# A change to a kernel

A Trainium2 kernel in Tile. Each change is traced through the code before it is run; then its result is given, and at the end why.

## The inputs

From the reference program:

~~~python
D_MODEL = 1024
BATCH = 1
SEQ = 256
DEPTH = 2
DEC_BATCH = 8
DEC_SEQ = 4
PAST_LEN = 2048
PAGE_SIZE = 128
RET_HEADS = 4
RET_DK = D_MODEL // 8
RET_DV = D_MODEL // 4
RET_QK = RET_HEADS * RET_DK
RET_V = RET_HEADS * RET_DV
HG_HEADS = 8
HG_DK = D_MODEL // HG_HEADS
HG_DV = D_MODEL // HG_HEADS
HG_W = HG_HEADS * HG_DK
LRU_W = D_MODEL
LRU_BLOCKS = 8
LRU_BD = LRU_W // LRU_BLOCKS
CONV_W = 4
LRU_C = 8.0
N_BRANCH = 3
FFN_HIDDEN = 2816
CHUNK = 64
ROPE_BASE = 10000.0
EPS = 1e-6
IN_SPLITS = (RET_QK, RET_QK, RET_V, RET_V, HG_W, HG_W, HG_W, HG_W, LRU_W, LRU_W, N_BRANCH * D_MODEL)
IN_WIDTH = sum(IN_SPLITS)
kernel_name = "hybrid_retention_hgrn2_rglru_decode_step"
_first_inputs = setup_inputs
_narrow_inputs = setup_inputs
~~~

The reference program's inputs, by name, type and shape:

~~~text
x_prompt: float32 [1, 256, 1024]
x_sample: float32 [8, 4, 1024]
state_ret: float32 [2, 8, 4, 128, 256]
state_hgrn: float32 [2, 8, 8, 128, 128]
state_lru: float32 [2, 8, 1024]
state_conv: float32 [2, 8, 3, 1024]
ffn1_norm: float32 [2, 1024]
ffn1_w_gate: float32 [2, 1024, 2816]
ffn1_w_up: float32 [2, 1024, 2816]
ffn1_w_down: float32 [2, 2816, 1024]
mix_norm: float32 [2, 1024]
w_in: float32 [2, 1024, 12288]
merge_bias: float32 [2, 3, 1024]
w_ret_o: float32 [2, 1024, 1024]
hgrn_lb_logits: float32 [2, 1024]
hgrn_norm: float32 [2, 1024]
w_hgrn_o: float32 [2, 1024, 1024]
conv_w: float32 [2, 4, 1024]
conv_b: float32 [2, 1024]
lru_w_a: float32 [2, 8, 128, 128]
lru_b_a: float32 [2, 1024]
lru_w_x: float32 [2, 8, 128, 128]
lru_b_x: float32 [2, 1024]
lru_lambda: float32 [2, 1024]
w_lru_o: float32 [2, 1024, 1024]
w_mix_out: float32 [2, 1024, 1024]
ffn2_norm: float32 [2, 1024]
ffn2_w_gate: float32 [2, 1024, 2816]
ffn2_w_up: float32 [2, 1024, 2816]
ffn2_w_down: float32 [2, 2816, 1024]
final_norm: float32 [1024]
~~~

## The kernel

This version passes the check below.

~~~python
import math
from contextlib import ExitStack
import numpy as np
import concourse.bacc as _bacc
import concourse.bass as bass
import concourse.tile as _tile
from concourse import mybir
from concourse._compat import with_exitstack
from concourse.bass_utils import run_bass_kernel_spmd as _run
F32 = mybir.dt.float32
F32R = mybir.dt.float32r
U32 = mybir.dt.uint32
AF = mybir.ActivationFunctionType
ALU = mybir.AluOpType
PSUM = bass.MemoryType.PSUM
P = 128
DEPTH = 2
D = 1024
NC = D // P
TP = 256
NB = 8
DS = 4
TS = NB * DS
T = TP + TS
FFN = 2816
NF = FFN // P
RH = 4
HH = 8
PAST = 2048
EPS = 1e-6
LP = 3 + TP + NB * (3 + DS)
LY = LP - 3
LS = 3 + TP
WB = 13
MAXACT = 3
LOOK = 2
NRAW = 5
EVAC = 200
DOWN = ((0, 8), (8, 15), (15, 22))
LEVELS = (1, 2, 4, 8, 16, 32, 64)
C_QR, C_KR, C_VR, C_GR = 0, 4, 8, 16
C_QH, C_FH, C_IH, C_GH = 24, 32, 40, 48
C_XL, C_GL, C_GATE = 56, 64, 72
PLAN = (
    ["H0", "X0", "X1", "X2", "X3", "H1", "X4", "X5", "X6", "X7", "H2", "R0", "H3"]
    + [f"GL{n}" for n in range(NC)] + ["H4"]
    + [f"T2{n}" for n in range(NC)] + ["H5"]
    + [f"OL{n}" for n in range(NC)]
    + ["H6", "R1", "H7", "R2", "R3"]
    + [f"GH{n}" for n in range(NC)] + [f"T1{n}" for n in range(NC)] + [f"OH{n}" for n in range(NC)]
    + [f"GR{n}" for n in range(NC)] + [f"T0{n}" for n in range(NC)] + [f"OR{n}" for n in range(NC)]
    + [f"OM{n}" for n in range(NC)]
)
def units_of(item):
    kind, n = item[:-1], int(item[-1])
    if kind == "H":
        return [("in", C_FH + n), ("in", C_QH + n), ("in", C_IH + n)]
    if kind == "R":
        return [("in", C_QR + n), ("in", C_KR + n), ("in", C_VR + 2 * n), ("in", C_VR + 2 * n + 1)]
    base = {"X": C_XL, "GL": C_GL, "GH": C_GH, "GR": C_GR,
            "T0": C_GATE, "T1": C_GATE + 8, "T2": C_GATE + 16}
    if kind in base:
        return [("in", base[kind] + n)]
    return [({"OL": "lru", "OH": "hgrn", "OR": "ret", "OM": "mix"}[kind], n)]
ORDER = [u for item in PLAN for u in units_of(item)]
PARAMS = {}
NPAR = 0
for _nm, _n in (
    ("ffn1_norm", 8), ("mix_norm", 8), ("ffn2_norm", 8), ("merge_bias", 24),
    ("hgrn_lb_logits", 8), ("hgrn_norm", 8), ("conv_w", 32), ("conv_b", 8),
    ("lru_b_a", 8), ("lru_b_x", 8), ("lru_lambda", 8),
):
    for _l in range(DEPTH):
        PARAMS[_nm, _l] = NPAR
        NPAR += _n
PARAMS["final_norm"] = NPAR
NPAR += 8
@with_exitstack
def tile_hybrid(ctx: ExitStack, tc, i, o):
    nc = tc.nc
    cp = ctx.enter_context(tc.tile_pool(name="cp", bufs=1))
    wrp = ctx.enter_context(tc.tile_pool(name="wrp", bufs=5))
    wsp = ctx.enter_context(tc.tile_pool(name="wsp", bufs=3))
    slp = ctx.enter_context(tc.tile_pool(name="slp", bufs=56))
    smp = ctx.enter_context(tc.tile_pool(name="smp", bufs=2))
    pacc = ctx.enter_context(tc.tile_pool(name="pacc", bufs=3, space=PSUM))
    pmix = ctx.enter_context(tc.tile_pool(name="pmix", bufs=5, space=PSUM))
    sets = {AF.Sigmoid: 2, AF.Sqrt: 3, AF.Exp: 6, AF.Ln: 6, AF.Silu: 18, AF.Gelu_apprx_tanh: 11, AF.Tanh: 0}
    groups = {"set": None, "cur": [], "prev": []}
    def order(ins):
        for p in groups["prev"]:
            tc.add_manual_dep(ins, p.name, mybir.DependencyInfo(
                mybir.DependencyClass.NoSync, mybir.DependencyReason.DATA), reason="table order")
        groups["cur"].append(ins)
    def act(out, src, func, table=None, **kw):
        s = sets.get(func) if table is None else table
        if s is not None and s != groups["set"]:
            groups["prev"], groups["cur"], groups["set"] = groups["cur"], [], s
            if s == 6:
                ld = nc.scalar.preload_act_table_set("natural_log_exp_and_others").ins
                order(ld)
                groups["prev"], groups["cur"] = [ld], []
        r = nc.scalar.activation(out, src, func, **kw)
        if s is not None:
            order(r.ins)
        return r
    tt = nc.vector.tensor_tensor
    stt = nc.vector.scalar_tensor_tensor
    mm = nc.tensor.matmul
    uid = [0]
    def nm(s):
        uid[0] += 1
        return f"{s}_{uid[0]}"
    def chunks(dt=F32, n=NC, w=T):
        return [slp.tile([P, LP], dt, tag="chunk", name=nm("chunk"))[:, :w] for _ in range(n)]
    def small(shape, dt=F32, tag="z", bufs=2):
        return smp.tile(shape, dt, tag=tag, name=nm(tag), bufs=bufs)
    def mixps():
        return pmix.tile([P, 512], F32, tag="mix", name=nm("mix"))
    def accps():
        return pacc.tile([P, 512], F32, tag="acc", name=nm("acc"))
    x = cp.tile([P, NC, T], F32, name="x")
    par = cp.tile([P, NPAR], F32, name="par")
    nc.sync.dma_start(par, i["params"])
    for n in range(0, NC, 2):
        nc.sync.dma_start(x[:, n : n + 2, :], i["x"][:, n : n + 2, :])
    consts = {}
    def const(name, shape, dt=F32):
        t = cp.tile(list(shape), dt, name="c_" + name)
        nc.gpsimd.dma_start(t, i[name])
        consts[name] = t
        return t
    ones = cp.tile([P, P], F32, name="ones")
    nc.vector.memset(ones, 1.0)
    eps = cp.tile([P, 1], F32, name="eps")
    nc.vector.memset(eps, EPS)
    onec = cp.tile([P, 1], F32, name="onec")
    nc.vector.memset(onec, 1.0)
    dsamp = const("dsamp", (TS, RH, TS))
    lmask = const("lmask", (P, 5, 64))
    ident = const("ident", (P, P))
    qdec = const("qdec", (P, RH, TS))
    kdec = const("kdec", (P, RH, 2))
    kdecs = const("kdecs", (96, RH))
    bmask = const("bmask", (96, NB))
    fold = const("fold", (64, TS))
    qms = []
    for j in range(1):
        qm = cp.tile([P, NB * 68], F32R, name=f"qm{j}")
        nc.gpsimd.memset(qm.bitcast(F32), 0.0)
        qms.append(qm)
    qmi = [0]
    def pcol(name, l=None, n=0, w=1):
        c = PARAMS[(name, l)] if l is not None else PARAMS[name]
        return par[:, c + n : c + n + w]
    stream = []
    for l in range(DEPTH):
        for w in (1, 2):
            if w == 2:
                stream += [(i["wmx"][l, j], NC) for j in range(len(ORDER))]
            stream += [(i[f"wgu{w}"][l, m, u], NC) for m in range(NF) for u in range(2)]
            for m in range(NC):
                for k0, k1 in DOWN:
                    stream.append((i[f"wd{w}"][l, m, :, k0 * P : k1 * P], k1 - k0))
    pos = {"load": 0, "split": 0}
    raws, splits = [], []
    def split(raw, n, pool, tags, bufs):
        hi = pool.tile([P, n, P], F32R, tag=tags[0], name=nm(tags[0]), bufs=bufs)
        lo = pool.tile([P, n, P], F32R, tag=tags[1], name=nm(tags[1]), bufs=bufs)
        act(hi, raw, AF.Copy)
        tt(lo, raw, hi.bitcast(F32), ALU.subtract)
        return hi, lo
    def next_w():
        while pos["split"] < len(stream) and len(splits) <= LOOK:
            while pos["load"] < len(stream) and len(raws) < NRAW:
                src, n = stream[pos["load"]]
                pos["load"] += 1
                raw = wrp.tile([P, NC * P], F32, tag="wr", name=nm("wr"))
                nc.sync.dma_start(raw[:, : n * P], src)
                raws.append((raw, n))
            raw, n = raws.pop(0)
            pos["split"] += 1
            wh = wsp.tile([P, NC, P], F32R, tag="wh", name=nm("wh"))
            wl = wsp.tile([P, NC, P], F32R, tag="wl", name=nm("wl"))
            rv = raw[:, : n * P].rearrange("p (k c) -> p k c", k=n)
            act(wh[:, :n, :], rv, AF.Copy)
            tt(wl[:, :n, :], rv, wh[:, :n, :].bitcast(F32), ALU.subtract)
            splits.append((wh, wl))
        return splits.pop(0)
    def gemm(ps, wh, wl, n, xh, xl, k0, first, last):
        for k in range(n):
            st = first and k == 0
            sp = last and k == n - 1
            mm(ps, wh[:, k, :], xh[k0 + k], start=st, stop=False)
            mm(ps, wh[:, k, :], xl[k0 + k], start=False, stop=False)
            mm(ps, wl[:, k, :], xh[k0 + k], start=False, stop=sp)
    def evac():
        return tc.high_priority(offset=EVAC)
    def post_x(n, gname, l, nx):
        xh, xl, ss = nx
        g = pcol(gname, l, n)
        act(xh[n], x[:, n, :], AF.Copy, scale=g)
        stt(xl[n], x[:, n, :], g, xh[n].bitcast(F32), op0=ALU.mult, op1=ALU.subtract)
        sum_sq(n, ss)
    def sum_sq(n, ss):
        if n == 0:
            act(ss, x[:, n, :], AF.Square)
        else:
            sq = small([P, T], tag="w", bufs=WB)
            act(sq, x[:, n, :], AF.Square)
            tt(ss, ss, sq, ALU.add)
    def new_norm():
        return chunks(F32R), chunks(F32R), small([P, T], tag="ss", bufs=2)
    def rstd_from(ps, scale, tag="w"):
        r = small([P, T], tag=tag, bufs=WB if tag == "w" else 2)
        act(r, ps, AF.Sqrt, bias=eps, scale=scale)
        nc.vector.reciprocal(r, r)
        return r
    def norm_rstd(ss):
        ps = accps()
        mm(ps[:, :T], ones, ss, start=True, stop=True)
        return rstd_from(ps[:, :T], 1.0 / D, tag="rstd")
    par2 = cp.tile([P, 6, 16], F32, name="par2")
    lam = pcol("lru_lambda", 0, 0, 16)
    ll0 = pcol("hgrn_lb_logits", 0, 0, 8)
    ll1 = pcol("hgrn_lb_logits", 1, 0, 8)
    act(par2[:, 0, :], lam, AF.Abs)
    act(par2[:, 0, :], par2[:, 0, :], AF.Exp, scale=-1.0)
    act(par2[:, 0, :], par2[:, 0, :], AF.Ln, bias=onec)
    nc.vector.tensor_scalar(par2[:, 1, :], lam, -1.0, 0.0, ALU.mult, ALU.max)
    tt(par2[:, 0, :], par2[:, 0, :], par2[:, 1, :], ALU.add)
    nc.vector.tensor_scalar(par2[:, 1, :], par2[:, 0, :], 8.0, None, ALU.mult)
    nc.vector.tensor_scalar(par2[:, 0, :], par2[:, 0, :], -8.0, None, ALU.mult)
    negc, posc = par2[:, 0, :], par2[:, 1, :]
    e0, e1, mx = par2[:, 2, :8], par2[:, 2, 8:], par2[:, 3, :8]
    tt(mx, ll0, ll1, ALU.max)
    tt(e0, ll0, mx, ALU.subtract)
    tt(e1, ll1, mx, ALU.subtract)
    act(par2[:, 2, :], par2[:, 2, :], AF.Exp)
    tt(mx, e0, e1, ALU.add)
    nc.vector.reciprocal(mx, mx)
    tt(e0, e0, mx, ALU.mult)
    tt(e1, e1, mx, ALU.mult)
    lb, oml = par2[:, 4, :8], par2[:, 4, 8:]
    tt(lb, e0, e1, ALU.add)
    tt(lb, lb, e0, ALU.subtract)
    nc.vector.tensor_scalar(oml, lb, -1.0, 1.0, ALU.mult, ALU.add)
    def ffn(l, which, nx, next_norm):
        xh, xl, ss = nx
        rstd = norm_rstd(ss)
        hh, hl = chunks(F32R, NF), chunks(F32R, NF)
        for m in range(NF):
            pg, pu = accps(), accps()
            for u, ps in ((0, pg), (1, pu)):
                wh, wl = next_w()
                gemm(ps[:, :T], wh, wl, NC, xh, xl, 0, True, True)
            with evac():
                zg = small([P, T], tag="z", bufs=4)
                tt(zg, pg[:, :T], rstd, ALU.mult)
                act(zg, zg, AF.Silu)
                zu = small([P, T], tag="z", bufs=4)
                tt(zu, pu[:, :T], rstd, ALU.mult)
                tt(zu, zu, zg, ALU.mult)
                hi, lo = hh[m], hl[m]
                act(hi, zu, AF.Copy)
                tt(lo, zu, hi.bitcast(F32), ALU.subtract)
            pump()
        ny = next_norm()
        for m in range(NC):
            ps = accps()
            for k0, k1 in DOWN:
                wh, wl = next_w()
                for kk in range(k0, k1):
                    a, b, j = hh[kk], hl[kk], kk - k0
                    mm(ps[:, :T], wh[:, j, :], a, start=kk == 0, stop=False)
                    mm(ps[:, :T], wh[:, j, :], b, start=False, stop=False)
                    mm(ps[:, :T], wl[:, j, :], a, start=False, stop=kk == NF - 1)
            with evac():
                stt(x[:, m, :], ps[:, :T], 0.5, x[:, m, :], op0=ALU.mult, op1=ALU.add)
                next_post(m, ny)
            pump()
        return ny
    state = {}
    active, queue, done = [], [], set()
    def start(gen, weight):
        if weight:
            queue.append([gen, weight])
        else:
            active.append([gen, 0])
    def pump():
        while queue and sum(a[1] for a in active) + queue[0][1] <= MAXACT:
            active.append(queue.pop(0))
        for a in list(active):
            try:
                next(a[0])
            except StopIteration:
                active.remove(a)
    def until(key):
        while key not in done:
            assert active or queue
            pump()
    def next_post(m, ny):
        gname, l = state["next"]
        if gname is None:
            sum_sq(m, ny[2])
        else:
            post_x(m, gname, l, ny)
    def mixer(l, nx):
        xh, xl, ss = nx
        rstd = norm_rstd(ss)
        seq = iter(ORDER)
        def unit(kind, idx, a, b):
            assert next(seq) == (kind, idx)
            wh, wl = next_w()
            ps = accps()
            gemm(ps[:, :T], wh, wl, NC, a, b, 0, True, True)
            return ps[:, :T]
        src = {"a": xh, "b": xl, "n": 0}
        na, nb = chunks(F32R), chunks(F32R)
        def renorm():
            for n in range(NC):
                w = small([P, T], tag="w", bufs=WB)
                stt(w, x[:, n, :], pcol("mix_norm", l, n), rstd, op0=ALU.mult, op1=ALU.mult)
                put_y(w, na, nb, n)
                if n % 3 == 2:
                    yield
        def unit_in(c):
            if src["n"] == 4:
                src["a"], src["b"] = na, nb
            src["n"] += 1
            return unit("in", c, src["a"], src["b"])
        def normed():
            return src["n"] > 4
        def zin(c):
            ps = unit_in(c)
            if normed():
                return ps
            with evac():
                z = small([P, T], tag="z", bufs=4)
                tt(z, ps, rstd, ALU.mult)
            return z
        def zsb(c):
            z = zin(c)
            if normed():
                t = small([P, T], tag="z", bufs=4)
                with evac():
                    act(t, z, AF.Copy)
                return t
            return z
        def put_y(y, yh, yl, n):
            act(yh[n], y, AF.Copy)
            tt(yl[n], y, yh[n].bitcast(F32), ALU.subtract)
        def seqs(a):
            return a.rearrange("p (b t) -> p b t", t=7)
        xx = chunks(F32, NC, LP)
        xcw = chunks(F32, NC, LP)
        xc = [a[:, :LY] for a in xcw]
        rr = chunks(F32, NC, LY)
        ii = chunks(F32, NC, LY)
        h0 = small([P, NC, NB], tag="h0", bufs=1)
        nc.gpsimd.dma_start(h0, i["state_lru"][l])
        cv0 = small([P, NC, NB, 3], tag="cv0", bufs=1)
        nc.gpsimd.dma_start(cv0, i["state_conv"][l])
        cr = small([P, T], tag="cr", bufs=1)
        sr = small([P, T], tag="sr", bufs=1)
        nc.gpsimd.dma_start(cr, i["cosc"])
        nc.gpsimd.dma_start(sr, i["sinc"])
        cvo = small([P, NC, 1 + NB, 3], tag="cvo", bufs=1)
        def lru_in(n):
            xn, xcn = xx[n], xc[n]
            xs = seqs(xn[:, LS:])
            lw = small([P, 2, P], tag="lw")
            nc.gpsimd.dma_start(lw, i["lru_w"][l, n])
            nc.gpsimd.memset(xn[:, 0:3], 0.0)
            nc.gpsimd.tensor_copy(xs[:, :, 0:3], cv0[:, n])
            ps = unit_in(C_XL + n)
            psv = ps[:, TP:].rearrange("p (b t) -> p b t", t=DS)
            with evac():
                if normed():
                    act(xn[:, 3:LS], ps[:, :TP], AF.Copy)
                    act(xs[:, :, 3:7], psv, AF.Copy)
                else:
                    tt(xn[:, 3:LS], ps[:, :TP], rstd[:, :TP], ALU.mult)
                    tt(xs[:, :, 3:7], psv, rstd[:, TP:].rearrange("p (b t) -> p b t", t=DS), ALU.mult)
            nc.gpsimd.tensor_copy(cvo[:, n, 0, :], xn[:, TP:LS])
            nc.gpsimd.tensor_copy(cvo[:, n, 1:, :], xs[:, :, 4:7])
            cw = PARAMS["conv_w", l]
            act(xcn, xn[:, 0:LY], AF.Identity, scale=par[:, cw + n : cw + n + 1], bias=pcol("conv_b", l, n))
            for t in range(1, 4):
                stt(xcn, xn[:, t : t + LY], par[:, cw + 8 * t + n : cw + 8 * t + n + 1], xcn,
                    op0=ALU.mult, op1=ALU.add)
            start(lru_gates(n, lw), weight=0)
            pump()
        def lru_gates(n, lw):
            yield
            for wi, dst, bias in ((0, rr, "lru_b_a"), (1, ii, "lru_b_x")):
                pl = mixps()
                mm(pl[:, :LY], lw[:, wi, :], xc[n], start=True, stop=True)
                act(dst[n], pl[:, :LY], AF.Sigmoid, bias=pcol(bias, l, n))
            tt(ii[n], ii[n], xc[n], ALU.mult)
        aa = [a[:, :LY] for a in xx]
        hs = xc
        lro = small([P, NC, 1 + NB], tag="lro", bufs=1)
        def lru_scan():
            yield
            yield
            nc.sync.dma_start(o["conv"][l], cvo)
            for n in range(NC):
                c = l * 8 + n
                act(aa[n], rr[n], AF.Exp, table=0, scale=negc[:, c : c + 1])
                act(rr[n], rr[n], AF.Tanh, scale=posc[:, c : c + 1])
            for n in range(NC):
                act(xc[n], aa[n], AF.Square)
                stt(rr[n], xc[n], 1.0, rr[n], op0=ALU.add, op1=ALU.mult)
                if n % 4 == 3:
                    yield
            yield
            for n in range(NC):
                act(rr[n], rr[n], AF.Sqrt)
            yield
            for n in range(NC):
                tt(ii[n], ii[n], rr[n], ALU.mult)
                nc.gpsimd.memset(aa[n][:, LS - 1 : LY : 7], 0.0)
                nc.gpsimd.tensor_copy(ii[n][:, LS - 1 : LY : 7], h0[:, n])
                nc.vector.tensor_tensor_scan(hs[n], aa[n], ii[n], 0.0, ALU.mult, ALU.add)
                nc.gpsimd.tensor_copy(lro[:, n, 0:1], hs[n][:, TP - 1 : TP])
                nc.gpsimd.tensor_copy(lro[:, n, 1:], hs[n][:, LS + 3 : LY : 7])
                done.add(("hs", l, n))
                if n % 2:
                    yield
            nc.sync.dma_start(o["lru"][l], lro)
        def replicate(z):
            zr = small([P, 96], tag="zrep", bufs=4)
            act(zr.rearrange("p (r t) -> p r t", r=3),
                z[:, TP:].unsqueeze(1).broadcast_to((P, 3, TS)), AF.Copy)
            return zr
        def tokens(z, zr):
            pt = mixps()
            for c in range(2):
                nc.tensor.transpose(pt[:, c * P : (c + 1) * P], z[:, c * P : (c + 1) * P], ident)
            nc.tensor.transpose(pt[:96, 2 * P : 3 * P], zr, ident)
            return pt
        def stack_v(z, zr, vT, vs, v1):
            pt = tokens(z, zr)
            act(vT, pt[:, : 2 * P].rearrange("p (c d) -> p c d", c=2), AF.Copy)
            act(vs, pt[:TS, 2 * P : 3 * P], AF.Copy)
            act(v1, pt[:96, 2 * P : 3 * P], AF.Copy)
            tt(v1[32:64], pt[32:64, 2 * P : 3 * P], v1[32:64].bitcast(F32), ALU.subtract)
        def sample_q(qs):
            qm = qms[0]
            qd = qm.rearrange("p (b c) -> p b c", c=68)
            q3 = qs.rearrange("p (b t) -> p b t", t=DS)
            act(qd[:, :, 0:DS], q3, AF.Copy)
            tt(qd[:, :, TS : TS + DS], q3, qd[:, :, 0:DS].bitcast(F32), ALU.subtract)
        def split_s(st):
            return [split(st[:, 4 * g : 4 * g + 4, :], 4, smp, ("sh", "sl"), 2) for g in range(2)]
        def sample_mm(pq, j, sp, ats, vs):
            qm = qms[0]
            dv = slice(j * P, (j + 1) * P)
            for b in range(NB):
                sh, sl = sp[b // 4]
                qb = qm[:, b * 64 : (b + 1) * 64]
                mm(pq[:64, dv], qb, sh[:, b % 4, :], start=b == 0, stop=False)
                if b == NB - 1:
                    mm(pq[:TS, dv], ats, vs, start=False, stop=False)
                mm(pq[:64, dv], qb, sl[:, b % 4, :], start=False, stop=b == NB - 1)
        def sample_out(pq, w):
            os_ = small([64, 2 * P], tag="os", bufs=2)
            act(os_[:, :w], pq[:64, :w], AF.Copy)
            return os_
        def bmasked(k1):
            km = small([96, NB, P], F32R, tag="km", bufs=1)
            tt(km, k1.bitcast(F32).unsqueeze(1).broadcast_to((96, NB, P)),
               bmask.unsqueeze(2).broadcast_to((96, NB, P)), ALU.mult)
            return km
        oh = chunks()
        def hgrn_head(h, f, k, q, qt, zv, zr):
            vT, vs = vtiles()
            v1 = small([96, P], F32R, tag="v1h", bufs=3)
            st = small([P, NB, P], tag="st", bufs=3)
            nc.gpsimd.dma_start(st, i["state_hgrn"][l, h])
            stack_v(zv, zr, vT, vs, v1)
            pd = mixps()
            for c in range(2):
                b0 = (1 - c) * P
                mm(pd[:, c * P : (c + 1) * P], k[:, b0 : b0 + P], q[:, b0 : b0 + P], start=True, stop=True)
            mm(pd[:TS, TP:T], k[:, TP:], q[:, TP:], start=True, stop=True)
            at = small([P, 3 * P], tag="at", bufs=2)
            ats = small([TS, TS], tag="ats", bufs=3)
            tt(at[:, : 2 * P].rearrange("p (c x) -> p c x", c=2), pd[:, : 2 * P].rearrange("p (c x) -> p c x", c=2),
               ident.unsqueeze(1).broadcast_to((P, 2, P)), ALU.mult)
            tt(ats, pd[:TS, TP:T], ident[:TS, :TS], ALU.mult)
            tot = f
            tots = small([P, T], tag="w", bufs=WB)
            toff = 0
            for li, hw in enumerate(LEVELS):
                if hw > 1:
                    yield
                if hw == 2 * DS:
                    pq = mixps()
                    sample_mm(pq, 0, sp, ats, vs)
                    os_ = sample_out(pq, P)
                w = T if hw < DS else TP
                pl = mixps()
                for c in range(2):
                    if hw >= 32:
                        break
                    b0 = (1 - c) * P
                    rv = qt[:, b0 : b0 + P].rearrange("p (n u j) -> p n u j", u=2, j=hw)[:, :, 1, :]
                    mm(pl[:, c * 64 : (c + 1) * 64], k[:, b0 : b0 + P], rv, start=True, stop=True)
                if hw >= 32:
                    for s0 in range(0, P, 2 * hw):
                        for c in range(2):
                            b0 = (1 - c) * P + s0
                            mm(pl[s0 : s0 + hw, c * hw : (c + 1) * hw], k[:, b0 : b0 + hw],
                               qt[:, b0 + hw : b0 + 2 * hw], start=True, stop=True)
                        act(at[s0 : s0 + hw, : 2 * P].rearrange("p (c x) -> p c x", c=2)[:, :, s0 + hw : s0 + 2 * hw],
                            pl[s0 : s0 + hw, : 2 * hw].rearrange("p (c x) -> p c x", c=2), AF.Copy)
                else:
                    av = at[:, : 2 * P].rearrange("p (c n u j) -> p c n u j", c=2, u=2, j=hw)[:, :, :, 1, :]
                    mv = lmask[:, li, :].rearrange("p (n j) -> p n j", j=hw).bitcast(U32)
                    nc.vector.copy_predicated(
                        av, mv.unsqueeze(1).broadcast_to((P, 2, 64 // hw, hw)),
                        pl[:, :P].rearrange("p (c n j) -> p c n j", c=2, j=hw))
                if hw < DS:
                    rv = qt[:, TP:].rearrange("p (n u j) -> p n u j", u=2, j=hw)[:, :, 1, :]
                    mm(pl[:TS, P : P + 16], k[:, TP:], rv, start=True, stop=True)
                    av = ats.rearrange("p (n u j) -> p n u j", u=2, j=hw)[:, :, 1, :]
                    nc.vector.copy_predicated(
                        av, lmask[:TS, li, :16].rearrange("p (n j) -> p n j", j=hw).bitcast(U32),
                        pl[:TS, P : P + 16].rearrange("p (n j) -> p n j", j=hw))
                nb = w // (2 * hw)
                tv = tot[:, : 2 * nb].rearrange("p (n u) -> p n u", u=2)
                qv = qt[:, :w].rearrange("p (n u j) -> p n u j", u=2, j=hw)[:, :, 1, :]
                kv = k[:, :w].rearrange("p (n u j) -> p n u j", u=2, j=hw)[:, :, 0, :]
                tt(qv, qv, tv[:, :, 0].unsqueeze(2).broadcast_to((P, nb, hw)), ALU.mult)
                tt(kv, kv, tv[:, :, 1].unsqueeze(2).broadcast_to((P, nb, hw)), ALU.mult)
                nt = tots[:, toff : toff + nb]
                toff += nb
                tt(nt, tv[:, :, 0], tv[:, :, 1], ALU.mult)
                tot = nt
                if hw == 2:
                    tot4 = nt
                    sample_q(qt[:, TP:])
                    sp = split_s(st)
            yield
            pl = mixps()
            mm(pl[:, :P], k[:, :P], qt[:, P : 2 * P], start=True, stop=True)
            act(at[:, 2 * P :], pl[:, :P], AF.Copy)
            nc.vector.tensor_scalar(k[:, :P], k[:, :P], tot[:, 1:2], None, ALU.mult)
            kr = replicate(k)
            yield
            po = mixps()
            mm(po[:, :TP], vT[:, 0, :], at[:, P:], start=True, stop=False)
            mm(po[:, P:TP], vT[:, 1, :], at[:, :P], start=False, stop=True)
            mm(po[:, TP:T], os_[:, :P], fold, start=True, stop=True)
            sq = small([P, T], tag="w", bufs=WB)
            act(sq, po[:, :T], AF.Square)
            act(oh[h], po[:, :T], AF.Copy)
            pt = tokens(k, kr)
            kT = small([P, 2, P], tag="kT")
            act(kT, pt[:, : 2 * P].rearrange("p (c d) -> p c d", c=2), AF.Copy)
            k1 = small([96, P], F32R, tag="k1")
            act(k1, pt[:96, 2 * P : 3 * P], AF.Copy)
            tt(k1[64:96], pt[64:96, 2 * P : 3 * P], k1[64:96].bitcast(F32), ALU.subtract)
            km = bmasked(k1)
            yield
            pr = mixps()
            mm(pr[:, :T], ones, sq, start=True, stop=True)
            r = rstd_from(pr[:, :T], 1.0 / P)
            stt(oh[h], oh[h], pcol("hgrn_norm", l, h), r, op0=ALU.mult, op1=ALU.mult)
            done.add(("oh", l, h))
            pst = mixps()
            for c in range(2):
                mm(pst[:, :P], kT[:, c, :], vT[:, c, :], start=c == 0, stop=c == 1)
            so = small([P, P], tag="so")
            act(so, pst[:, :P], AF.Copy)
            nc.sync.dma_start(o["hgrn_p"][l, h], so)
            for g in range(2):
                yield
                pu = mixps()
                for b in range(4):
                    mm(pu[:, b * P : (b + 1) * P], km[:, 4 * g + b, :], v1, start=True, stop=True)
                for b in range(4):
                    bb = 4 * g + b
                    stt(st[:, bb, :], st[:, bb, :], tot4[:, 64 + bb : 65 + bb], pu[:, b * P : (b + 1) * P],
                        op0=ALU.mult, op1=ALU.add)
            nc.sync.dma_start(o["hgrn_s"][l, h], st)
        def do_h(h):
            while queue:
                pump()
            zf = zin(C_FH + h)
            f = small([P, T], tag="w", bufs=WB)
            k = small([P, T], tag="w", bufs=WB)
            with evac():
                act(f, zf, AF.Sigmoid)
                act(k, zf, AF.Sigmoid, scale=-1.0)
            if l > 0:
                nc.vector.tensor_scalar(f, f, oml[:, h : h + 1], lb[:, h : h + 1], ALU.mult, ALU.add)
                nc.vector.tensor_scalar(k, k, oml[:, h : h + 1], None, ALU.mult)
            pump()
            zq = zin(C_QH + h)
            q = small([P, T], tag="w", bufs=WB)
            with evac():
                act(q, zq, AF.Sigmoid)
                tt(q, q, zq, ALU.mult)
            qt = small([P, T], tag="w", bufs=WB)
            tt(qt, q, f, ALU.mult)
            pump()
            zv = zsb(C_IH + h)
            zr = replicate(zv)
            start(hgrn_head(h, f, k, q, qt, zv, zr), weight=1)
            pump()
        merged = chunks()
        yhl = {br: None for br in range(3)}
        gts = {}
        def outputs(br):
            if yhl[br] is None:
                yhl[br] = (chunks(F32R), chunks(F32R))
            return yhl[br]
        def do_gl(n):
            until(("hs", l, n))
            yh, yl = outputs(2)
            ps = zin(C_GL + n)
            z = small([P, T], tag="z", bufs=4)
            with evac():
                act(z, ps, AF.Gelu_apprx_tanh)
            y = small([P, T], tag="w", bufs=WB)
            tt(y[:, :TP], z[:, :TP], hs[n][:, :TP], ALU.mult)
            hv = seqs(xcw[n][:, LS:])[:, :, :DS]
            tt(y[:, TP:].rearrange("p (b t) -> p b t", t=DS), z[:, TP:].rearrange("p (b t) -> p b t", t=DS),
               hv, ALU.mult)
            put_y(y, yh, yl, n)
        def do_gate(br, n):
            if n == 0:
                gts[br] = chunks()
            g = gts[br][n]
            ps = unit_in(C_GATE + 8 * br + n)
            with evac():
                act(g, ps, AF.Sigmoid, bias=pcol("merge_bias", l, 8 * br + n))
        orr = chunks()
        def rotary(c):
            ps = unit_in(c)
            z = small([P, T], tag="w", bufs=WB)
            with evac():
                t = small([P, T], tag="w", bufs=WB)
                tt(z, ps, cr, ALU.mult)
                tt(t[0:64], ps[64:128], sr[64:128], ALU.mult)
                tt(t[64:128], ps[0:64], sr[0:64], ALU.mult)
            tt(z, z, t, ALU.add)
            return z
        def ret_head(h, q, k, kr, vv, v1):
            sts = []
            for j in range(2):
                st = small([P, NB, P], tag="st", bufs=3)
                nc.gpsimd.dma_start(st, i["state_ret"][l, h, j])
                sts.append(st)
            dm = small([P, TP], tag="dm", bufs=1)
            nc.gpsimd.dma_start(dm, i["dmask"][h])
            qd = small([P, TS], tag="qd")
            tt(qd, q[:, TP:], qdec[:, h, :], ALU.mult)
            sample_q(qd)
            sp = split_s(sts[0])
            yield
            psc = mixps()
            mm(psc[:, :TP], k[:, :P], q[:, :TP], start=True, stop=True)
            mm(psc[:, TP : TP + P], k[:, P : 2 * P], q[:, P : 2 * P], start=True, stop=True)
            mm(psc[:TS, 384 : 384 + TS], k[:, TP:], q[:, TP:], start=True, stop=True)
            at = small([P, 3 * P], tag="at", bufs=2)
            ats = small([TS, TS], tag="ats", bufs=3)
            tt(at[:, :TP], psc[:, :TP], dm, ALU.mult)
            tt(at[:, TP:], psc[:, TP : TP + P], dm[:, :P], ALU.mult)
            tt(ats, psc[:TS, 384 : 384 + TS], dsamp[:, h, :], ALU.mult)
            yield
            pq = mixps()
            sample_mm(pq, 0, sp, ats, vv[0][1])
            sp = split_s(sts[1])
            yield
            sample_mm(pq, 1, sp, ats, vv[1][1])
            os_ = sample_out(pq, 2 * P)
            yield
            sqs = []
            for j in range(2):
                dv = slice(j * P, (j + 1) * P)
                po = mixps()
                mm(po[:, :TP], vv[j][0][:, 0, :], at[:, :TP], start=True, stop=False)
                mm(po[:, P:TP], vv[j][0][:, 1, :], at[:, TP:], start=False, stop=True)
                mm(po[:, TP:T], os_[:, dv], fold, start=True, stop=True)
                sq = small([P, T], tag="w", bufs=WB)
                act(sq, po[:, :T], AF.Square)
                act(orr[2 * h + j], po[:, :T], AF.Copy)
                sqs.append(sq)
            tt(sqs[0], sqs[0], sqs[1], ALU.add)
            yield
            pr = mixps()
            mm(pr[:, :T], ones, sqs[0], start=True, stop=True)
            r = rstd_from(pr[:, :T], 1.0 / (2 * P))
            for j in range(2):
                tt(orr[2 * h + j], orr[2 * h + j], r, ALU.mult)
            done.add(("or", l, h))
            yield
            pt = tokens(k, kr)
            kT = small([P, 2, P], tag="kT")
            for c in range(2):
                act(kT[:, c, :], pt[:, c * P : (c + 1) * P], AF.Copy, scale=kdec[:, h, c : c + 1])
            k1 = small([96, P], F32R, tag="k1")
            act(k1, pt[:96, 2 * P : 3 * P], AF.Copy, scale=kdecs[:, h : h + 1])
            stt(k1[64:96], pt[64:96, 2 * P : 3 * P], kdecs[64:96, h : h + 1], k1[64:96].bitcast(F32),
                op0=ALU.mult, op1=ALU.subtract)
            km = bmasked(k1)
            yield
            pst = mixps()
            for j in range(2):
                for c in range(2):
                    mm(pst[:, j * P : (j + 1) * P], kT[:, c, :], vv[j][0][:, c, :], start=c == 0, stop=c == 1)
            dec4 = math.exp(4.0 * math.log1p(-(2.0 ** (-5.0 - h))))
            for j in range(2):
                so = small([P, P], tag="so")
                act(so, pst[:, j * P : (j + 1) * P], AF.Copy)
                nc.sync.dma_start(o["ret_p"][l, h, j], so)
            for g in range(4):
                yield
                pu = mixps()
                for b in range(2):
                    mm(pu[:, b * TP : (b + 1) * TP], km[:, 2 * g + b, :], v1.rearrange("p j d -> p (j d)"),
                       start=True, stop=True)
                pv = pu.rearrange("p (b j d) -> p b j d", b=2, j=2)
                for j in range(2):
                    sv = sts[j][:, 2 * g : 2 * g + 2, :]
                    stt(sv, sv, dec4, pv[:, :, j, :], op0=ALU.mult, op1=ALU.add)
            for j in range(2):
                nc.sync.dma_start(o["ret_s"][l, h, j], sts[j])
        def do_r(h):
            q = rotary(C_QR + h)
            pump()
            k = rotary(C_KR + h)
            kr = replicate(k)
            pump()
            while queue:
                pump()
            vv = [vtiles() for _ in range(2)]
            v1 = small([96, 2, P], F32R, tag="v1r", bufs=2)
            for j in range(2):
                zv = zsb(C_VR + 2 * h + j)
                zr = replicate(zv)
                start(ret_v(zv, zr, *vv[j], v1[:, j, :]), weight=0)
                pump()
            start(ret_head(h, q, k, kr, vv, v1), weight=2)
        def ret_v(zv, zr, vT, vs, v1):
            yield
            stack_v(zv, zr, vT, vs, v1)
        def vtiles():
            return small([P, 2, P], tag="vT", bufs=5), small([TS, P], tag="vs", bufs=5)
        def do_g(br, cg, oo, n):
            until(("oh", l, n) if br == 1 else ("or", l, n // 2))
            yh, yl = outputs(br)
            ps = zin(cg + n)
            z = small([P, T], tag="z", bufs=4)
            with evac():
                act(z, ps, AF.Silu)
            tt(z, z, oo[n], ALU.mult)
            put_y(z, yh, yl, n)
        mhl = {}
        def do_o(br, kind, n):
            yh, yl = outputs(br)
            ps = unit(kind, n, yh, yl)
            with evac():
                if br == 2:
                    tt(merged[n], ps, gts[br][n], ALU.mult)
                    return
                tm = small([P, T], tag="w", bufs=WB)
                tt(tm, ps, gts[br][n], ALU.mult)
                tt(merged[n], merged[n], tm, ALU.add)
                if br == 0:
                    if n == 0:
                        mhl[0] = (chunks(F32R), chunks(F32R))
                    put_y(merged[n], *mhl[0], n)
        def do_mix(n):
            if n == 0:
                mhl[1] = new_norm()
            ps = unit("mix", n, *mhl[0])
            with evac():
                tt(x[:, n, :], ps, x[:, n, :], ALU.add)
                post_x(n, "ffn2_norm", l, mhl[1])
        run = {
            "H": do_h, "R": do_r, "GL": do_gl, "OM": do_mix,
            "GH": lambda n: do_g(1, C_GH, oh, n), "GR": lambda n: do_g(0, C_GR, orr, n),
            "T0": lambda n: do_gate(0, n), "T1": lambda n: do_gate(1, n), "T2": lambda n: do_gate(2, n),
            "OL": lambda n: do_o(2, "lru", n), "OH": lambda n: do_o(1, "hgrn", n), "OR": lambda n: do_o(0, "ret", n),
        }
        def do_x(n):
            lru_in(n)
            if n == NC - 1:
                start(lru_scan(), weight=0)
        run["X"] = do_x
        start(renorm(), weight=0)
        for item in PLAN:
            run[item[:-1]](int(item[-1]))
            if item[0] not in "HRX":
                pump()
        return mhl[1]
    nx = new_norm()
    for n in range(NC):
        post_x(n, "ffn1_norm", 0, nx)
    for l in range(DEPTH):
        state["next"] = ("mix_norm", l)
        nx = ffn(l, 1, nx, new_norm)
        nx = mixer(l, nx)
        if l + 1 < DEPTH:
            state["next"] = ("ffn1_norm", l + 1)
            nx = ffn(l, 2, nx, new_norm)
        else:
            state["next"] = (None, None)
            nx = ffn(l, 2, nx, lambda: (None, None, small([P, T], tag="ss", bufs=2)))
    while active or queue:
        pump()
    rstd = norm_rstd(nx[2])
    for n in range(NC):
        yo = small([P, T], tag="z", bufs=4)
        stt(yo, x[:, n, :], pcol("final_norm", None, n), rstd, op0=ALU.mult, op1=ALU.mult)
        nc.sync.dma_start(o["y"][:, n, :], yo)
def shape_constants():
    pos = np.concatenate([np.arange(TP), PAST + np.arange(TS) % DS]).astype(np.float32)
    half = P // 2
    inv = np.power(np.float32(10000.0), -np.arange(0, P, 2, dtype=np.float32) / np.float32(P)).astype(np.float32)
    ang = (inv[:, None] * pos[None, :]).astype(np.float32).astype(np.float64)
    cosc = np.concatenate([np.cos(ang), np.cos(ang)], 0)
    sinc = np.concatenate([np.sin(ang), -np.sin(ang)], 0)
    assert half * 2 == P
    lg = np.log1p(-np.exp2(-5.0 - np.arange(RH)))
    scale = P ** -0.5
    s = np.arange(P)[:, None]
    t = np.arange(TP)[None, :]
    dm = [np.where(t >= s, np.exp(g * np.maximum(t - s, 0)) * scale, 0.0) for g in lg]
    dmask = np.stack(dm, 0)
    a = np.arange(TS)
    ok = (a[:, None] // DS == a[None, :] // DS) & (a[None, :] >= a[:, None])
    dsamp = np.stack([np.where(ok, np.exp(g * np.maximum(a[None, :] - a[:, None], 0)) * scale, 0.0) for g in lg], 1)
    qdec = np.broadcast_to(np.stack([np.exp(g * (a % DS + 1.0)) for g in lg], 0)[None], (P, RH, TS))
    tok = np.arange(TP).reshape(2, P)
    kdec = np.stack([np.exp(g * (TP - 1.0 - tok)) * scale for g in lg], 0).transpose(2, 0, 1)
    kdecs = np.stack([np.exp(g * (DS - 1.0 - np.arange(96) % DS)) * scale for g in lg], 1)
    bmask = (np.arange(96)[:, None] % TS // DS == np.arange(NB)[None, :]).astype(np.float32)
    lm = np.zeros((P, 5, 64), np.float32)
    for li, hw in enumerate(LEVELS[:5]):
        c = np.arange(64)
        tt_ = (c // hw) * 2 * hw + hw + c % hw
        sr = np.arange(P)
        m = (sr[:, None] // (2 * hw) == tt_[None, :] // (2 * hw)) & (sr[:, None] % (2 * hw) < hw)
        lm[:, li, :] = m
    ident = np.eye(P)
    fold = (np.arange(64)[:, None] % TS == np.arange(TS)[None, :]).astype(np.float32)
    out = dict(fold=fold, cosc=cosc, sinc=sinc, dmask=dmask, dsamp=dsamp, lmask=lm, ident=ident,
               qdec=qdec, kdec=kdec, kdecs=kdecs, bmask=bmask)
    return {k: np.ascontiguousarray(v, dtype=np.float32) for k, v in out.items()}
def pack(inputs):
    a = {k: np.asarray(v) for k, v in inputs.items()}
    f = {}
    xt = np.concatenate([a["x_prompt"][0], a["x_sample"].reshape(TS, D)], 0)
    f["x"] = xt.T.reshape(NC, P, T).transpose(1, 0, 2)
    for w in (1, 2):
        g = a[f"ffn{w}_w_gate"].reshape(DEPTH, NC, P, NF, P)
        u = a[f"ffn{w}_w_up"].reshape(DEPTH, NC, P, NF, P)
        gu = np.stack([g, u], 0)
        f[f"wgu{w}"] = gu.transpose(1, 4, 0, 3, 2, 5).reshape(DEPTH, NF, 2, P, NC * P)
        d = a[f"ffn{w}_w_down"].reshape(DEPTH, NF, P, NC, P)
        f[f"wd{w}"] = d.transpose(0, 3, 2, 1, 4).reshape(DEPTH, NC, P, NF * P)
    src = {"in": "w_in", "lru": "w_lru_o", "hgrn": "w_hgrn_o", "ret": "w_ret_o", "mix": "w_mix_out"}
    wmx = np.empty((DEPTH, len(ORDER), P, NC, P), a["w_in"].dtype)
    for j, (kind, n) in enumerate(ORDER):
        wmx[:, j] = a[src[kind]][:, :, n * P : (n + 1) * P].reshape(DEPTH, NC, P, P).transpose(0, 2, 1, 3)
    f["wmx"] = wmx.reshape(DEPTH, len(ORDER), P, NC * P)
    par = np.empty((P, NPAR), np.float32)
    for key, c in PARAMS.items():
        v = a[key[0]][key[1]] if isinstance(key, tuple) else a[key]
        v = v.reshape(-1, P).T
        par[:, c : c + v.shape[1]] = v
    f["params"] = par
    f["lru_w"] = np.stack([a["lru_w_a"], a["lru_w_x"]], 3)
    f["state_ret"] = a["state_ret"].reshape(DEPTH, NB, RH, P, 2, P).transpose(0, 2, 4, 3, 1, 5)
    f["state_hgrn"] = a["state_hgrn"].transpose(0, 2, 3, 1, 4)
    f["state_lru"] = a["state_lru"].reshape(DEPTH, NB, NC, P).transpose(0, 3, 2, 1)
    f["state_conv"] = a["state_conv"].reshape(DEPTH, NB, 3, NC, P).transpose(0, 4, 3, 1, 2)
    f.update(shape_constants())
    return {k: np.ascontiguousarray(v) for k, v in f.items()}
OUTS = {
    "y": (P, NC, T),
    "ret_p": (DEPTH, RH, 2, P, P),
    "ret_s": (DEPTH, RH, 2, P, NB, P),
    "hgrn_p": (DEPTH, HH, P, P),
    "hgrn_s": (DEPTH, HH, P, NB, P),
    "lru": (DEPTH, P, NC, 1 + NB),
    "conv": (DEPTH, P, NC, 1 + NB, 3),
}
def unpack(r):
    y = r["y"].transpose(1, 0, 2).reshape(D, T).T
    lru = r["lru"].transpose(0, 3, 2, 1).reshape(DEPTH, 1 + NB, D)
    conv = r["conv"].transpose(0, 3, 4, 2, 1).reshape(DEPTH, 1 + NB, 3, D)
    out = (
        y[:TP].reshape(1, TP, D),
        y[TP:].reshape(NB, DS, D),
        r["ret_p"].transpose(0, 1, 3, 2, 4).reshape(DEPTH, 1, RH, P, 2 * P),
        r["ret_s"].transpose(0, 4, 1, 3, 2, 5).reshape(DEPTH, NB, RH, P, 2 * P),
        r["hgrn_p"].reshape(DEPTH, 1, HH, P, P),
        r["hgrn_s"].transpose(0, 3, 1, 2, 4),
        lru[:, :1],
        lru[:, 1:],
        conv[:, :1],
        conv[:, 1:],
    )
    return tuple(np.ascontiguousarray(v) for v in out)
def kernel(**inputs):
    feed = pack(inputs)
    nc = _bacc.Bacc("TRN2", target_bir_lowering=False, num_devices=1)
    ins = {
        k: nc.dram_tensor("in_" + k, list(v.shape), mybir.dt.from_np(v.dtype), kind="ExternalInput").ap()
        for k, v in feed.items()
    }
    outs = {k: nc.dram_tensor("out_" + k, list(s), F32, kind="ExternalOutput").ap() for k, s in OUTS.items()}
    with _tile.TileContext(nc) as tc:
        tile_hybrid(tc, ins, outs)
    nc.finalize()
    r = _run(nc, [{"in_" + k: v for k, v in feed.items()}], core_ids=[0])
    return unpack({k: np.asarray(r.results[0]["out_" + k]) for k in OUTS})
~~~

## The check

Each version is built for the chip and then run in the instruction-level simulator with its race detector on. The run must end, and the outputs must be finite and agree with the reference within bounds. A version can fail by a data race, a semaphore race, a deadlock, NaN or inf, wrong values, a read of memory that it has not written, or a refusal by the build. The simulator fills memory that was never written with NaN and refuses most reads of bytes that still belong to an earlier tile. Tile gives a tile its slot at its first write; tiles of one tag take their slots in the order in which the code first writes them, while other ready work may be reordered; a deadlock over slots is found when the kernel is built.

## Change 1, to the kernel above

~~~diff
--- before.py
+++ after.py
@@ -213,8 +213,12 @@
         return chunks(F32R), chunks(F32R), small([P, T], tag="ss", bufs=2)
     def rstd_from(ps, scale, tag="w"):
         r = small([P, T], tag=tag, bufs=WB if tag == "w" else 2)
-        act(r, ps, AF.Sqrt, bias=eps, scale=scale)
-        nc.vector.reciprocal(r, r)
+        if tag == "w":
+            act(r, ps, AF.Ln, bias=eps, scale=scale)
+            act(r, r, AF.Exp, scale=-0.5)
+        else:
+            act(r, ps, AF.Sqrt, bias=eps, scale=scale)
+            nc.vector.reciprocal(r, r)
         return r
     def norm_rstd(ss):
         ps = accps()
@@ -247,13 +251,14 @@
     nc.vector.tensor_scalar(oml, lb, -1.0, 1.0, ALU.mult, ALU.add)
     def ffn(l, which, nx, next_norm):
         xh, xl, ss = nx
-        rstd = norm_rstd(ss)
         hh, hl = chunks(F32R, NF), chunks(F32R, NF)
         for m in range(NF):
             pg, pu = accps(), accps()
             for u, ps in ((0, pg), (1, pu)):
                 wh, wl = next_w()
                 gemm(ps[:, :T], wh, wl, NC, xh, xl, 0, True, True)
+            if m == 0:
+                rstd = norm_rstd(ss)
             with evac():
                 zg = small([P, T], tag="z", bufs=4)
                 tt(zg, pg[:, :T], rstd, ALU.mult)
@@ -307,7 +312,6 @@
             post_x(m, gname, l, ny)
     def mixer(l, nx):
         xh, xl, ss = nx
-        rstd = norm_rstd(ss)
         seq = iter(ORDER)
         def unit(kind, idx, a, b):
             assert next(seq) == (kind, idx)
@@ -320,7 +324,7 @@
         def renorm():
             for n in range(NC):
                 w = small([P, T], tag="w", bufs=WB)
-                stt(w, x[:, n, :], pcol("mix_norm", l, n), rstd, op0=ALU.mult, op1=ALU.mult)
+                stt(w, x[:, n, :], pcol("mix_norm", l, n), src["r"], op0=ALU.mult, op1=ALU.mult)
                 put_y(w, na, nb, n)
                 if n % 3 == 2:
                     yield
@@ -328,7 +332,10 @@
             if src["n"] == 4:
                 src["a"], src["b"] = na, nb
             src["n"] += 1
-            return unit("in", c, src["a"], src["b"])
+            ps = unit("in", c, src["a"], src["b"])
+            if src["n"] == 1:
+                src["r"] = norm_rstd(ss)
+            return ps
         def normed():
             return src["n"] > 4
         def zin(c):
@@ -337,7 +344,7 @@
                 return ps
             with evac():
                 z = small([P, T], tag="z", bufs=4)
-                tt(z, ps, rstd, ALU.mult)
+                tt(z, ps, src["r"], ALU.mult)
             return z
         def zsb(c):
             z = zin(c)
@@ -380,8 +387,8 @@
                     act(xn[:, 3:LS], ps[:, :TP], AF.Copy)
                     act(xs[:, :, 3:7], psv, AF.Copy)
                 else:
-                    tt(xn[:, 3:LS], ps[:, :TP], rstd[:, :TP], ALU.mult)
-                    tt(xs[:, :, 3:7], psv, rstd[:, TP:].rearrange("p (b t) -> p b t", t=DS), ALU.mult)
+                    tt(xn[:, 3:LS], ps[:, :TP], src["r"][:, :TP], ALU.mult)
+                    tt(xs[:, :, 3:7], psv, src["r"][:, TP:].rearrange("p (b t) -> p b t", t=DS), ALU.mult)
             nc.gpsimd.tensor_copy(cvo[:, n, 0, :], xn[:, TP:LS])
             nc.gpsimd.tensor_copy(cvo[:, n, 1:, :], xs[:, :, 4:7])
             cw = PARAMS["conv_w", l]
@@ -793,9 +800,10 @@
             if n == NC - 1:
                 start(lru_scan(), weight=0)
         run["X"] = do_x
-        start(renorm(), weight=0)
         for item in PLAN:
             run[item[:-1]](int(item[-1]))
+            if item == PLAN[0]:
+                start(renorm(), weight=0)
             if item[0] not in "HRX":
                 pump()
         return mhl[1]
~~~

### Trace

1. Hunks in the diff's order.
 - `rstd_from`: for `tag == "w"` the Sqrt and reciprocal become Ln (bias `eps`) then Exp with scale -0.5. Tag "rstd" keeps the old pair.
 - `ffn`: `norm_rstd(ss)` moves behind the two gemms of m=0. Touches PSUM tag "acc" (3 slots), tags "rstd" and "ss".
 - `mixer`: the early `rstd = norm_rstd(ss)` goes away.
 - `renorm`: reads `src["r"]` in place of `rstd`.
 - `unit_in`: after the first unit, sets `src["r"] = norm_rstd(ss)`.
 - `zin` and `lru_in`: read `src["r"]`.
 - PLAN loop: `start(renorm(), weight=0)` moves from before the loop to after item "H0". Touches `active`, and through it the write order of `na`, `nb` (tag "chunk").

2. Ln/Exp in `rstd_from`. Does the pair compute the same number on legal operands? Ln gives ln(scale·ps + eps), and Exp of -0.5 times that is (scale·ps + eps)^-0.5. The input is a sum of squares, so the argument is at least 1e-6 and Ln is finite. ScalarE reads PSUM and writes SBUF. The bias `eps` is a [P,1] tile set by memset near the top. Both functions map to set 6, and `act` issues `preload_act_table_set("natural_log_exp_and_others")` when the set changes. The Trainium skill states that this set holds both exp and ln. The reads of `r` follow its write through one tile. Nothing wrong here.

3. Table order. Could the NoSync edges form a cycle? `order(ins)` adds edges only from instructions of the previous group, already traced, to later ones. When set 6 is entered, the preload takes edges from `prev` and becomes the sole `prev`. Every edge points forward in program order, and the Ln and Exp precede the `stt` that uses `r`. The edges close no cycle.

4. `ffn`, acc slots. m=0: `pg`, `pu` are both written by gemms, taking two of three slots. `norm_rstd` then writes a third acc tile with `mm(ps[:, :T], ones, ss, ...)`, and Sqrt reads it. At m=1 the new `pg` and `pu` need two slots: that of the norm tile, freed first, by Sqrt, and that of the first `pg`, freed by `tt(zg, pg[:, :T], rstd, ...)`. That needs `rstd`, whose matmul comes earlier on TensorE than the gemm of m=1. So the wait is on work already issued. With 288 fp32 columns each output sits inside one 2 KiB bank. `rstd` is bound at m=0 before its first read and stays bound for m=1..21. The tag "ss" has 2 slots: the current `ss` is last read by this matmul, and the next `ss` comes after all 22 m. Closed.

5. `mixer`, who sets `src["r"]` before reads. The first unit is H0's `("in", C_FH + 0)`. `unit_in` raises `src["n"]` to 1, runs the gemm, then calls `norm_rstd(ss)` and stores it. `zin` then reads it. For the later units `src["n"]` is 2, 3 and so on, so it is set once. `lru_in` reads it at X0 with `normed()` false (`src["n"]` is 4, and 4 > 4 is false). Acc use is `ps` plus the norm tile, two of three slots. The key exists before each read.

6. `renorm` timing before the change, by hand. The generator writes `na[n]`, `nb[n]` for n=0,1,2, yields at n=2, then 3,4,5, yields at n=5, then 6,7 and ends: three `next` calls. In the old code it sat in `active` before H0. `do_h(0)` calls `pump()` after `k`, after `qt`, and after `start(hgrn_head(...))`. Each pump makes one `next` on each member of `active`. So all eight chunks of both lists were written inside H0.

7. `renorm` timing after the change. `start(renorm(), weight=0)` now runs once `do_h(0)` has returned, so H0's three pumps have passed. The following line, `if item[0] not in "HRX": pump()`, does not pump for "H0". Next item is X0: `lru_in(0)` calls `unit_in(C_XL + 0)` with `src["n"]` 3, so `if src["n"] == 4` is not taken, and the unit uses `xh`, `xl`; `src["n"]` becomes 4. At its end `pump()` runs once: `renorm` writes `na[0..2]` and `nb[0..2]` and yields. Item "X0" again gets no pump in the loop.

8. X1: how much of `na` exists when it is read? `lru_in(1)` reaches `unit_in` before its own `pump()`. `src["n"]` is 4, so `src["a"], src["b"] = na, nb`. `gemm` runs k=0..7 with `mm(ps, wh[:, k, :], xh[k0 + k], ...)` and the matching `xl`. For k=0,1,2 the tiles were written. For k=3..7 no instruction has yet written `na[3]`..`na[7]` or `nb[3]`..`nb[7]`. Does anything else pump in between? `next_w` only loads and splits weights; `unit` calls `accps` and `gemm`; the `until` calls belong to GL, GH and GR. `while queue: pump()` is in `do_h` and `do_r`, not reached between X0 and X1. Nothing closes the suspicion.

9. What do those matmuls meet? Tile derives dependencies from the program order of accesses, so a read traced before the write gets no read-after-write edge; the later `act(yh[n], y, AF.Copy)` would at most be ordered behind it. A tile gets its slot at its first write, and `na[3]` has none at this point. The bytes, wherever the operand points, were never written under that tile's name: stale chunk bytes of the preceding `ffn` or unwritten memory. X2 repeats it for k=6,7, since X1's pump brings only n=3..5. X2's pump brings 6 and 7, so X3 is clean.

10. Is it certain? The pump counts are fixed by Python at trace time and do not depend on the schedule. Layer 0's mixer already does it. On entry `active` holds no `renorm`, and no other code writes `na` or `nb`.

11. Weighing. The Ln/Exp pair, the later `norm_rstd`, the slots and the name `src["r"]` all hold. The moved `start(renorm(), ...)` makes X1 read ten tiles, and X2 four, ahead of any write, on every schedule. The forecast is a failure as a read of memory not written or still holding another tile's data, met before wrong values or NaN could be compared. A refusal or a stall while building over the unplaced tile is a smaller possibility.

Verdict before the run: it reads memory that it has not written, or goes out of bounds (chance of passing: 3 in 100).

### Result

The version read memory that it had not written, or went out of bounds.

~~~text
RuntimeError: Attempt to read data for sbuf tensor chunk_408_2537 (id: 375) accessed memory that's potentially conflicting with
  - chunk_54_211 (line 115, id: 74)
~~~

## Trying a fix

Steps 7 and 8 found it. The read `chunk_408_2537` (id 375) is likely an entry of `na` or `nb` that X1 takes too early; `chunk_54_211` (id 74, line 115) is the conflicting tile. `renorm` must start inside H0, once `src["r"]` exists.

~~~diff
--- before.py
+++ after.py
@@ -336,4 +336,5 @@
             if src["n"] == 1:
                 src["r"] = norm_rstd(ss)
+                start(renorm(), weight=0)
             return ps
         def normed():
@@ -803,6 +804,4 @@
         for item in PLAN:
             run[item[:-1]](int(item[-1]))
-            if item == PLAN[0]:
-                start(renorm(), weight=0)
             if item[0] not in "HRX":
                 pump()
~~~

`renorm` joins `active` right after `src["r"]` is set, before the three pumps of `do_h(0)`. They write entries 0-2, 3-5 and 6-7 of `na` and `nb`, so X1 reads written tiles, and the "chunk" and "w" tags keep their old write order. The delayed norm stays. What remains is a fault hidden so far, in the Ln/Exp table order or in the slots of "acc"; both look sound from the code. Chance of passing: 90 in 100.

The patched version passed the check.

The pass confirms that starting `renorm` inside H0 cures the fault; it was not run on a chip. Only the start after H0 is given up. "`renorm` must start inside H0" is too strong: a start before the loop would do too, since `queue` is empty there and the first `next` comes after `src["r"]` is set. No run tests the Ln/Exp pair or either delayed norm alone.

## Why change 1 failed

The deciding rule is in the code: a generator emits its writes only when pumped, and a read traced before the write cannot depend on it. In the kernel before the change, starting `renorm` ahead of the loop protected these lines. By the code a chip would be harmed too: the matmuls would multiply by bytes that `renorm` had not written (not run).

The trace in hindsight. Steps 7 and 8 decided it, and they hold. The result decides step 9's doubt for the first read in favour of stale bytes. Counted by the calls of `nm`, `chunk_408` is `na[3]`, the first tile that X1 reads too early, and `chunk_54`, which the message names as the conflicting tile, is `hl[7]` of the `ffn` before this mixer. The build did not refuse the kernel. X2's early read is the same fault; the run stopped before it, and the patched version does not have it. The patched version keeps the Ln/Exp pair and the later `norm_rstd`, and so supports steps 2 to 5 in the simulator only.

To carry over. When a change moves the start of a generator that is advanced by scattered `pump()` calls, count the pumps between the new start and the first read of each tile it writes, and compare that with the number of `next` calls it needs.
